# A change to a kernel

A Trainium2 kernel in Tile. Each change is traced through the code before it is run; then its result is given, and at the end why.

## The inputs

From the reference program:

~~~python
D_MODEL = 1024
BATCH = 1
SEQ = 256
DEPTH = 1
GRID_W = 64
CTX_LEN = 256
N_MIXERS = 4
N_MOD = 6
EPS = 1e-6
FFN_HIDDEN = -(-8 * D_MODEL // (3 * 256)) * 256
GLA_HEADS = 4
GLA_QK = D_MODEL // 2
GLA_VD = D_MODEL
GLA_DK = GLA_QK // GLA_HEADS
GLA_DV = GLA_VD // GLA_HEADS
GLA_RANK = 16
GLA_GATE_NORM = 16.0
GLA_CHUNK = 64
GLA_IN = 2 * GLA_QK + GLA_VD + D_MODEL + 2 * GLA_RANK
HY_SHORT = 3
HY_BANDS = 16
HY_EMB = 1 + 2 * HY_BANDS
HY_FILTER_DIM = 64
HY_DECAY_TARGET = 1e-2
HY_FAST_DECAY = 0.3
HY_SLOW_DECAY = 1.5
ML_HEADS = 4
ML_INNER = 2 * D_MODEL
ML_DH = ML_INNER // ML_HEADS
ML_BLOCK = 4
ML_NBLOCKS = ML_INNER // ML_BLOCK
ML_CONV = 3
ML_CHUNK = 64
S5_GROUP = 16
S5_GROUPS = D_MODEL // S5_GROUP
S5_STATE = 64
S5_DT_MIN = 1e-3
S5_DT_MAX = 1e-1
N_GLA = (DEPTH + 3) // N_MIXERS
N_HY = (DEPTH + 2) // N_MIXERS
N_ML = (DEPTH + 1) // N_MIXERS
N_S5 = DEPTH // N_MIXERS
CHUNK = 64
A_HEADS = 8
A_DK = 128
A_DV = 128
A_CONV = 4
A_W = A_HEADS * A_DV
B_HEADS = 16
def setup_inputs(seed=0):
    out = dict(first_inputs(seed))
    for name, value in second_inputs(seed + 1).items():
        if name != "x":
            out[name + "_2"] = value
    return out
def setup_inputs(seed=0):
    import zlib
    import numpy as np
    out = dict(_drawn_inputs(seed))
    spreads = {}
    factors = {'gla_norm_g': 5.529,
     'b_ada_2': 3.086,
     'b_gate_2': 8.0,
     'a_log_2': 5.908,
     'norm_a_2': 8.0,
     'rel_bias_2': 5.005,
     'ln1_b_2': 2.781,
     'b_conv_ffn_2': 7.932,
     'ln2_b_2': 2.849}
    for name, (base, spread) in spreads.items():
        noise = np.random.default_rng([zlib.crc32(name.encode()), seed]).standard_normal(out[name].shape)
        drawn = base * np.exp(spread * noise) if base else spread * noise
        out[name] = jnp.asarray(drawn.astype(out[name].dtype))
    for name, factor in factors.items():
        out[name] = (out[name] * factor).astype(out[name].dtype)
    return out
~~~

## The kernel

This version passes the check below. Parts that the changes do not touch are left out, as marked.

~~~python
from contextlib import ExitStack
import concourse.bass as bass
import concourse.tile as tile
from concourse import mybir
from concourse._compat import with_exitstack
F32 = mybir.dt.float32
F32R = mybir.dt.float32r
I32 = mybir.dt.int32
ACT = mybir.ActivationFunctionType
ALU = mybir.AluOpType
AX = mybir.AxisListType
PSUM = bass.MemoryType.PSUM
T = 256
D = 1024
KT = D // 128
# ... lines 16 to 25 left out
        n += w
    return out, n
COLS, NCOLS = _table(("c", 16), ("modb", 48), ("ng0", 8), ("ng2", 8), ("glag", 2), ("c2", 8), ("adab", 48),
                     ("conva", 96), ("convf", 132), ("bconvf", 44), ("norma", 1), ("alog", 8), ("dtb", 8),
# ... lines 30 to 35 stand in the diff
        self.hi = [net.t([128, 2, T], "c2", dt=F32R) for _ in range(nk // 2)]
        self.lo = [net.t([128, 2, T], "c2", dt=F32R) for _ in range(nk // 2)]
    def h(self, k, s=slice(None)):
        return self.hi[k // 2][:, k % 2, s]
    def l(self, k, s=slice(None)):
        return self.lo[k // 2][:, k % 2, s]
def tok(t):
    return slice(t * 128, t * 128 + 128)
class Net:
    def __init__(self, ctx, tc, a, dump=None):
        self.tc, self.nc, self.a, self.dump = tc, tc.nc, a, dump or {}
        self.te, self.ve, self.sc, self.gp = tc.nc.tensor, tc.nc.vector, tc.nc.scalar, tc.nc.gpsimd
        self.sb = ctx.enter_context(tc.tile_pool(name="sb", bufs=1))
        self.ps = ctx.enter_context(tc.tile_pool(name="ps", bufs=1, space=PSUM))
        self.dram = ctx.enter_context(tc.tile_pool(name="dram", bufs=1, space=bass.MemoryType.DRAM))
        self.n = 0
        self.n_split = 0
        self.share = 0
        self.m = {}
        self.side = []
        self.tasks = []
    def t(self, shape, tag, bufs=1, dt=F32):
        self.n += 1
        return self.sb.tile(shape, dt, name=f"{tag}_{self.n}", tag=tag, bufs=TAGS.get(tag, bufs))
    def bank(self, shape=None, tag="aux", bufs=4):
        self.n += 1
        b = self.ps.tile([128, 512], F32, name=f"{tag}_{self.n}", tag=tag, bufs=bufs)
        if shape is None:
# ... lines 64 to 73 left out
    def out(self, name, ap):
        if name in self.dump:
            self.nc.sync.dma_start(out=self.dump[name], in_=ap)
    def consts(self):
# ... lines 78 to 90 left out
        self.after = self.t([128, 128], "after")
        sel(self.after, ones, -1, 1, -1, 128)
        self.before = self.t([128, 128], "before")
# ... lines 94 to 114 left out
        for s in (1, -1):
# ... lines 116 to 119 left out
            self.mask.append(m)
# ... lines 121 to 123 left out
    def row(self, name, c):
        o, w = ROWS[name]
        r = self.t([128, 512], "c2")
        self.gp.dma_start(out=r, in_=self.a["rows"][0:1, o + c * 512:o + c * 512 + 512].partition_broadcast(128))
        return r
    def power(self, m, n):
        r = self.t([128, n], f"rsr{n}", bufs=4)
        self.gp.tensor_tensor(out=r, in0=m, in1=self.mhalf[:, 0:n], op=ALU.pow)
        return r
    def rsqrt(self, ss, scale, eps, n):
        m = self.t([128, n], f"rsm{n}", bufs=4)
        self.ve.tensor_scalar(out=m, in0=ss, scalar1=scale, scalar2=eps, op0=ALU.mult, op1=ALU.add)
        return self.power(m, n)
    def sumsq(self, x, n, out):
        j = self.t([128, 512], "junk", bufs=2)
        self.sc.activation(out=j[:, 0:n], in_=x, func=ACT.Square, accum_out=out)
    def rms(self, halves):
        s2 = self.t([128, 2], "s2", bufs=4)
        for c in range(2):
            self.sumsq(halves[c], 512, s2[:, c:c + 1])
        ss = self.t([128, 1], "ss", bufs=4)
        self.ve.tensor_tensor(out=ss, in0=s2[:, 0:1], in1=s2[:, 1:2], op=ALU.add)
        return self.rsqrt(ss, 1.0 / D, EPS, 1)
    def sigmoid_small(self, x, n, tag):
        r = self.t([128, n], tag)
        self.sc.activation(out=r, in_=x, func=ACT.Exp, scale=-1.0)
        self.ve.tensor_scalar(out=r, in0=r, scalar1=1.0, scalar2=None, op0=ALU.add)
        self.ve.reciprocal(out=r, in_=r)
# ... lines 152 to 154 left out
        self.ve.tensor_tensor(out=r, in0=r, in1=x, op=ALU.mult)
# ... lines 156 to 160 left out
    def raw_tile(self, nk, n):
        return self.t([128, nk, n], "raw")
    def raw(self, w, k0, nk, *cols):
        r = self.raw_tile(nk, sum(n for _, n in cols))
        o = 0
        for c0, n in cols:
            self.nc.sync.dma_start(
                out=r[:, :, o:o + n], in_=w[k0 * 128:(k0 + nk) * 128, c0:c0 + n].rearrange("(k p) n -> p k n", p=128))
            o += n
        return r
    def split(self, r):
        h = self.t(list(r.shape), "wh", dt=F32R)
        self.sc.copy(out=h, in_=r)
        l = self.t(list(r.shape), "wl", dt=F32R)
        self.n_split += 1
        eng = self.gp if self.share and self.n_split % self.share == 0 else self.ve
        eng.tensor_tensor(out=l, in0=r, in1=h.bitcast(F32), op=ALU.subtract)
        return h, l
    def plan(self):
        a = self.a
        out = []
        def cols(w, *first, n=512):
            for c in first:
                step = 4 if n == 512 else 8
                out.append([(w, k, step, (c, n)) for k in range(0, KT, step)])
        def rows(w, nk):
            first = nk % 4
            for k0, n in ([(0, first)] if first else []) + [(k, 4) for k in range(first, nk, 4)]:
                out.append([(w, k0, n, (c, 512)) for c in (0, 512)])
        def pairs(w):
            for c in range(0, FF, 256):
                out.append([(w, k, 4, (c, 256), (FF + c, 256)) for k in (0, 4)])
# ... lines 193 to 195 left out
        rows(a["gla_w_out"], KT)
        pairs(a["ffn_w_in"])
        rows(a["ffn_w_out"], KF)
# ... lines 199 to 206 left out
        cols(w, *(b + 3 * D + 512 * c for c in (2, 3, 0, 1)))
        rows(a["w_branch_b"], KT)
        rows(a["w_branch_a"], KT)
        rows(a["w_o"], KT)
# ... lines 211 to 216 stand in the diff
        blocks = []
        for w, k0, nk, *c in self.chunks[len(self.loaded)]:
            r = self.raw(w, k0, nk, *c)
            if r.shape[2] < 512:
                blocks.append((k0, c[0][0], *self.split(r)))
# ... lines 222 to 232 stand in the diff
            while q:
                try:
                    next(q[0])
                    break
                except StopIteration:
                    q.pop(0)
    def drain(self, q):
        while q:
            self.tick()
    def mm3(self, out, sh, sl, mh, ml, first, last):
        te = self.te
        te.matmul(out=out, lhsT=sh, rhs=mh, start=first, stop=False)
        te.matmul(out=out, lhsT=sh, rhs=ml, start=False, stop=False)
        te.matmul(out=out, lhsT=sl, rhs=mh, start=False, stop=last)
    def token_block(self, p, block, x, tt, nk=KT):
        k0, _, h, l = block
        s = tok(tt)
        for i in range(h.shape[1]):
            k = k0 + i
            self.mm3(p, x.h(k, s), x.l(k, s), h[:, i, :], l[:, i, :], k == 0, k == nk - 1)
    def by_token(self, blocks, x, n=512, apart=False):
        ps = [self.bank([128, n], "mm") for _ in range(2)]
        for t, b in ([(t, b) for t in range(2) for b in blocks] if apart else
                     [(t, b) for b in blocks for t in range(2)]):
            self.token_block(ps[t], b, x, t)
            if t or apart:
                self.tick()
        return ps
    def by_channel(self, p, blocks, x, c, m=128):
        for k0, _, h, l in blocks:
            for i in range(h.shape[1]):
                k = k0 + i
                self.mm3(p, h[:, i, c:c + m], l[:, i, c:c + m], x.h(k), x.l(k), k == 0, k == KT - 1)
    def channel_banks(self, blocks, x):
        te = self.te
        ps = [self.bank([128, 2, T], "mm") for _ in range(2)]
        for k0, _, h, l in blocks:
            for i in range(h.shape[1]):
                k = k0 + i
                for n in range(4):
                    c = slice(n * 128, n * 128 + 128)
                    p, j = ps[n // 2], n % 2
                    te.matmul(out=p[:, j, :], lhsT=h[:, i, c], rhs=x.h(k), start=k == 0 and j == 0, stop=False)
                    te.matmul(out=p[:, j, :], lhsT=h[:, i, c], rhs=x.l(k), start=False, stop=False)
                    te.matmul(out=p[:, j, :], lhsT=l[:, i, c], rhs=x.h(k), start=False,
                              stop=k == KT - 1 and j == 1)
            self.tick()
        return ps
    def channel_banks_by_token(self, blocks, x):
        out = [self.bank([128, 2, T]) for _ in range(2)]
        for t, p in enumerate(self.by_token(blocks, x, apart=True)):
            u = self.t([128, 512], "c2")
            self.sc.copy(out=u, in_=p)
            for i in range(4):
# ... lines 287 to 296 stand in the diff
                    [(b, t) for t in range(2) for b in blocks]
            for b, t in order:
                self.token_block(p[t][b[1] // 512], b, x, t, nk)
                if k == nk or t:
                    self.tick()
        for tt in range(2):
            finish(tt, p[tt])
    def modulated(self, xn, A, B, x, tt):
        s = tok(tt)
        for b in range(2):
            p = self.bank([128, 4, 128])
            tmp = self.t([128, 4, 128], "hT", bufs=3)
            for i in range(4):
                self.te.transpose(out=p[:, i, :], in_=xn[b][:, i * 128:(i + 1) * 128], identity=self.ident)
            for i in range(4):
# ... lines 312 to 314 left out
                self.ve.tensor_scalar(out=tmp[:, i, :], in0=p[:, i, :], scalar1=A[:, k:k + 1],
                                      scalar2=B[:, k:k + 1], op0=ALU.mult, op1=ALU.add)
# ... lines 317 to 320 left out
    def transposed(self, y, x, b, tt, scale):
        s = tok(tt)
# ... lines 323 to 331 left out
    def mods_first(self):
        nc, te, ve = self.nc, self.te, self.ve
        w = self.a["mod_w"]
        cs = self.cs = self.silu_small(self.col("c"), 16, "silc")
        ch = self.t([128, 16], "csh", dt=F32R)
        ve.tensor_copy(out=ch, in_=cs)
        cl = self.t([128, 16], "csl", dt=F32R)
        ve.tensor_tensor(out=cl, in0=cs, in1=ch.bitcast(F32), op=ALU.subtract)
        rows = [self.bank([2, 512], "mm") for _ in range(4)]
        for k in range(KT):
            r = self.raw_tile(4, 512)
# ... lines 343 to 351 stand in the diff
            (self.sc.copy if j % 2 else ve.tensor_copy)(out=r, in_=rows[j])
            for c in range(4):
                te.transpose(out=p[:, 4 * j + c, :], in_=r[:, c * 128:(c + 1) * 128], identity=self.ident[0:2, 0:2])
        b = self.col("modb")[:, 0:16]
        g = self.col("ng0")
        self.AB0 = []
        for z in range(2):
            A = self.t([128, 8], f"A0{z}")
            B = self.t([128, 8], f"B0{z}")
            ve.tensor_tensor(out=B, in0=p[:, 0:8, z], in1=b[:, 0:8], op=ALU.add)
            ve.tensor_tensor(out=A, in0=p[:, 8:16, z], in1=b[:, 8:16], op=ALU.add)
            ve.scalar_tensor_tensor(out=A, in0=A, scalar=1.0, in1=g, op0=ALU.add, op1=ALU.mult)
            self.AB0.append((A, B))
    def mod_unit(self, w, c0, cs, step):
        acc = self.t([128, 512], "c2")
        for k0 in (0, 4):
            r = self.raw(w, k0, 4, (c0, 512))
            for i in range(4):
                k = k0 + i
                c = cs[:, k * step:k * step + 1]
                if k == 0:
                    self.ve.tensor_scalar(out=acc, in0=r[:, i, :], scalar1=c, scalar2=None, op0=ALU.mult)
                else:
                    self.ve.scalar_tensor_tensor(out=acc, in0=r[:, i, :], scalar=c, in1=acc,
                                                 op0=ALU.mult, op1=ALU.add)
        return acc
    def mod_col(self, w, j, cs, step, bias, tag):
        m = self.t([128, 8], tag)
        for u in range(2):
            acc = self.mod_unit(w, j * D + u * 512, cs, step)
# ... lines 382 to 385 left out
            self.ve.tensor_tensor(out=m[:, c], in0=p, in1=bias[:, 8 * j + 4 * u:8 * j + 4 * u + 4], op=ALU.add)
            yield
        self.m[tag] = m
    def mod_row(self, w, j, cs, step, bias, tag, gain=None):
        g = []
        for u in range(2):
            acc = self.mod_unit(w, j * D + u * 512, cs, step)
# ... lines 393 to 395 left out
            self.ve.tensor_tensor(out=r, in0=p, in1=r, op=ALU.add)
            if gain:
                self.gp.tensor_tensor(out=r, in0=r, in1=self.row(gain, u), op=ALU.mult)
            g.append(r)
            yield
        self.m[tag] = g
    def bg(self, n=1):
        for _ in range(n):
            while self.side:
                try:
                    next(self.side[0])
                    break
                except StopIteration:
                    self.side.pop(0)
    def need(self, *tags):
        for tag in tags:
            while tag not in self.m:
                self.bg()
    def start_side(self):
        w, b = self.a["mod_w"], self.col("modb")
        c2 = self.silu_small(self.col("c2"), 8, "silc2")
        w2, b2 = self.a["w_ada"], self.col("adab")
        self.side = [
            self.mod_row(w, 2, self.cs, 2, "modb2", "g1", "ng1"),
            self.mod_col(w, 3, self.cs, 2, b, "sh1"), self.mod_col(w, 4, self.cs, 2, b, "sc1"),
            self.mod_row(w, 5, self.cs, 2, "modb5", "g2", "ng3"),
# ... lines 422 to 426 left out
    def scale_col(self, tag, gain=None):
        self.need(tag)
        A = self.t([128, 8], "A" + tag)
        if gain is None:
            self.ve.tensor_scalar(out=A, in0=self.m[tag], scalar1=1.0, scalar2=None, op0=ALU.add)
# ... lines 432 to 442 stand in the diff
            ve.tensor_scalar(out=xn, in0=xin[c], scalar1=r, scalar2=None, op0=ALU.mult)
            p = self.bank([128, 4, 128])
            for i in range(4):
# ... lines 446 to 452 stand in the diff
            for j in range(2):
                k = 2 * i + j
                self.sc.activation(out=x.h(k), in_=u[:, j, :], func=ACT.Identity,
                                   scale=A[:, k:k + 1], bias=B[:, k:k + 1])
                self.ve.tensor_scalar(out=u[:, j, :], in0=u[:, j, :], scalar1=A[:, k:k + 1],
                                      scalar2=B[:, k:k + 1], op0=ALU.mult, op1=ALU.add)
            self.ve.tensor_tensor(out=x.lo[i], in0=u, in1=x.hi[i].bitcast(F32), op=ALU.subtract)
        return x
    def log_decays(self, p, g, z):
        te, ve, sc, gp = self.te, self.ve, self.sc, self.gp
        a = self.t([33, T], "glr", bufs=2)
        gp.memset(a[32:33, :], 1.0)
        sc.copy(out=a[0:32, :], in_=p)
        for t in range(2):
            for d in range(2):
                yield
                p = self.bank()
                te.matmul(out=p, lhsT=a[:, tok(t)], rhs=self.wg[d])
# ... lines 471 to 476 left out
    def context_keys(self, g, kc, kend):
        te, ve, sc = self.te, self.ve, self.sc
        for t in range(2):
            for d in range(2):
                yield
# ... lines 482 to 490 left out
                kend[d, t] = x
    def gla_scores(self, g, q, k, qm, diag, off):
        te, ve, sc, gp = self.te, self.ve, self.sc, self.gp
        km, E = {}, {}
        for t in range(2):
            both = []
            for d in range(2):
                qm[d, t] = self.t([128, 4, 128], "c2")
                km[d, t] = self.t([128, 4, 128], "c2")
                E[d, t] = self.t([128, 3, 4], "ecol", bufs=4)
                last = 127 if d == 0 else 0
                for i in range(2):
                    yield
# ... lines 504 to 508 left out
                    eq = self.t([128, 2, 130], "eq", bufs=2)
                    ek = self.t([128, 2, 128], "ek", bufs=2)
                    sc.activation(out=eq, in_=p, func=ACT.Exp, scale=1.0 / 16)
                    sc.activation(out=ek, in_=p[:, :, 0:128], func=ACT.Exp, scale=-1.0 / 16)
                    ve.tensor_tensor(out=qm[d, t][:, hs, :], in0=eq[:, :, 0:128], in1=q[i][:, :, tok(t)], op=ALU.mult)
                    ve.tensor_tensor(out=km[d, t][:, hs, :], in0=ek, in1=k[i][:, :, tok(t)], op=ALU.mult)
# ... lines 515 to 518 left out
                yield
                p = self.bank([128, 4, 128])
                for h in range(4):
                    te.matmul(out=p[:, h, :], lhsT=km[d, t][:, h, :], rhs=qm[d, t][:, h, :])
# ... lines 523 to 525 left out
                both.append(x)
            gp.tensor_tensor(out=both[0], in0=both[0], in1=both[1], op=ALU.add)
            diag.append(both[0])
        for d in range(2):
            t0, t1 = (0, 1) if d == 0 else (1, 0)
            yield
            def scale(v, t, n):
                ve.tensor_tensor(out=v, in0=v, in1=self.wide(E[d, t][:, n, :], 128), op=ALU.mult)
            scale(km[d, t0], t0, 1)
            scale(qm[d, t0], t0, 0)
            scale(qm[d, t1], t1, 0)
            yield
# ... lines 538 to 558 stand in the diff
            p = self.bank([128, 2, 256])
            for i in range(2):
# ... lines 561 to 567 stand in the diff
            r2 = self.rsqrt(ss, 1.0 / 256, EPS, 2)
            for i in range(2):
                u = y[t, c][:, i * 256:(i + 1) * 256]
                ve.scalar_tensor_tensor(out=u, in0=p[:, i, :], scalar=r2[:, i:i + 1], in1=u,
                                        op0=ALU.mult, op1=ALU.mult)
            yield
            p = self.bank([128, 4, 128])
            s = tok(t)
            for i in range(4):
                te.transpose(out=p[:, i, :], in_=y[t, c][:, i * 128:(i + 1) * 128], identity=self.ident)
            for i in range(4):
                k = 4 * c + i
                gc = gcol[:, i % 2:i % 2 + 1]
                sc.activation(out=yT.h(k, s), in_=p[:, i, :], func=ACT.Copy, scale=gc)
                ve.scalar_tensor_tensor(out=yT.l(k, s), in0=p[:, i, :], scalar=gc,
# ... lines 583 to 595 stand in the diff
        for d in range(2):
            gp.dma_start(out=self.wg[d], in_=self.a["gla_gate"][:, d * 512:(d + 1) * 512])
# ... lines 598 to 604 stand in the diff
            side.append(self.log_decays(p, g, z))
        b = self.take()
        qk = []
        for n, s in enumerate((1.0, 128.0 ** -0.5)):
            if n:
                b = self.take()
            u = []
            for p in self.channel_banks(b, xl):
                u.append(self.t([128, 2, T], "c2"))
# ... lines 614 to 620 stand in the diff
                    sc.copy(out=kc[-1], in_=p)
        side.append(self.context_keys(g, kc, kend))
        side.append(self.gla_scores(g, qk[1], qk[0], qm, diag, off))
        for c in range(2):
            for t, p in enumerate(self.by_token(self.take(), xl)):
# ... lines 626 to 644 stand in the diff
        for c in range(2):
            y = self.t([128, 512], "c2")
            self.ve.scalar_tensor_tensor(out=y, in0=p[c], scalar=r, in1=g[c], op0=ALU.mult, op1=ALU.mult)
            self.ve.tensor_tensor(out=self.x[tt][c], in0=self.x[tt][c], in1=y, op=ALU.add)
    def ffn_up(self, x, act):
        out = X(self, KF)
        for c in range(KF // 2):
            b = self.take()
            ps = self.channel_banks(b, x) if c else self.channel_banks_by_token(b, x)
# ... lines 654 to 657 left out
    def first(self):
        ve = self.ve
        y = self.gla()
        A = self.scale_col("sc1", self.col("ng2"))
        self.need("g1", "sh1")
        x = X(self, KT)
        def finish(tt, p):
            self.add_normed(tt, p, self.m["g1"])
            for c in range(2):
                self.out(f"lat1{tt}{c}", self.x[tt][c])
            r = self.rms(self.x[tt])
            xn = [self.t([128, 512], "c2") for _ in range(2)]
# ... lines 670 to 676 stand in the diff
            ve.tensor_tensor(out=s, in0=s, in1=u, op=ALU.mult)
            return s
        s = self.ffn_up(x, act)
        self.need("g2", "sh2")
        A2 = self.scale_col("sc2")
        x2 = X(self, KT)
        def finish2(tt, p):
            self.add_normed(tt, p, self.m["g2"])
            for c in range(2):
                self.out(f"lat2{tt}{c}", self.x[tt][c])
            self.modulated(self.x[tt], A2, self.m["sh2"], x2, tt)
        self.project(s, KF, finish2)
        return x2
    def delta_gates(self, ps):
        ve, sc, te = self.ve, self.sc, self.te
        ea = self.t([128, 8], "ea")
        sc.activation(out=ea, in_=self.col("alog"), func=ACT.Exp)
        G = []
        for t in range(2):
            ba = self.t([128, 16], "ba", bufs=2)
            ve.tensor_copy(out=ba, in_=ps[t])
            beta = self.sigmoid_small(ba[:, 0:8], 8, f"beta{t}")
            a = self.t([128, 8], f"a{t}")
            ve.tensor_tensor(out=a, in0=ba[:, 8:16], in1=self.col("dtb"), op=ALU.add)
            u = self.t([128, 8], "sp_u", bufs=2)
            sc.activation(out=u, in_=a, func=ACT.Abs)
            sc.activation(out=u, in_=u, func=ACT.Exp, scale=-1.0)
            z = self.t([128, 8], "sp_z", bufs=2)
            ve.tensor_scalar(out=z, in0=u, scalar1=2.0, scalar2=None, op0=ALU.add)
            ve.reciprocal(out=z, in_=z)
            ve.tensor_tensor(out=z, in0=z, in1=u, op=ALU.mult)
            w = self.t([128, 8], "sp_w", bufs=2)
            ve.tensor_tensor(out=w, in0=z, in1=z, op=ALU.mult)
            p = self.t([128, 8], "sp_p", bufs=2)
            ve.tensor_scalar(out=p, in0=w, scalar1=1.0 / 15, scalar2=1.0 / 13, op0=ALU.mult, op1=ALU.add)
            for n in (11, 9, 7, 5, 3, 1):
                ve.tensor_tensor(out=p, in0=p, in1=w, op=ALU.mult)
                ve.tensor_scalar(out=p, in0=p, scalar1=1.0 / n, scalar2=None, op0=ALU.add)
            ve.tensor_tensor(out=p, in0=p, in1=z, op=ALU.mult)
            ve.tensor_scalar(out=a, in0=a, scalar1=0.0, scalar2=None, op0=ALU.max)
            ve.scalar_tensor_tensor(out=p, in0=p, scalar=2.0, in1=a, op0=ALU.mult, op1=ALU.add)
            g = self.t([128, 8], f"dg{t}")
            ve.scalar_tensor_tensor(out=g, in0=p, scalar=-1.0, in1=ea, op0=ALU.mult, op1=ALU.mult)
            half = self.t([128, 8], f"hb{t}")
            ve.tensor_scalar(out=half, in0=beta, scalar1=0.5, scalar2=None, op0=ALU.mult)
            x = dict(g=g, beta=beta, half=half)
            p = self.bank([128, 2, 8])
            te.matmul(out=p[:, 0, :], lhsT=self.upto, rhs=g)
            te.matmul(out=p[:, 1, :], lhsT=self.after, rhs=g)
            e = self.t([128, 2, 8], f"de{t}")
            sc.activation(out=e, in_=p, func=ACT.Exp)
            nb = self.t([128, 8], f"nb{t}")
            ve.scalar_tensor_tensor(out=nb, in0=e[:, 0, :], scalar=-1.0, in1=beta, op0=ALU.mult, op1=ALU.mult)
            x.update(eb=e[:, 0, :], end=e[:, 1, :], nb=nb)
            G.append(x)
        return G
    def conv_a(self, p, i):
        ve, sc = self.ve, self.sc
        w = self.col("conva")
        y = self.t([128, 2, T], "c2")
        for j in range(2):
            o = 4 * (i + j)
            sc.activation(out=y[:, j, :], in_=p[:, j, :], func=ACT.Copy, scale=w[:, o + 3:o + 4])
            for d in (1, 2, 3):
                ve.scalar_tensor_tensor(out=y[:, j, d:], in0=p[:, j, :T - d], scalar=w[:, o + 3 - d:o + 4 - d],
                                        in1=y[:, j, d:], op0=ALU.mult, op1=ALU.add)
        th = self.t([128, 2, T], "c2")
        sc.activation(out=th, in_=y, func=ACT.Tanh, scale=0.5)
        ve.scalar_tensor_tensor(out=y, in0=th, scalar=1.0, in1=y, op0=ALU.add, op1=ALU.mult)
        return y
    def head_T(self, y, hg, t):
        p = self.bank([128, 4, 128])
        for i in range(4):
            self.te.transpose(out=p[:, i, :], in_=y[2 * hg + i // 2][:, i % 2, tok(t)], identity=self.ident)
        return p
    def delta_keys(self, k, hg, t, G, K):
        ve, sc, te, gp = self.ve, self.sc, self.te, self.gp
        p = self.head_T(k, hg, t)
        ss = self.t([128, 4], "kss", bufs=2)
# ... lines 756 to 759 left out
        ve.tensor_tensor(out=kn, in0=p, in1=self.wide(r, 128), op=ALU.mult)
        gs = self.t([128, 4, 128], "c2")
        for i in range(4):
            h = 4 * hg + i
            gp.tensor_scalar(out=gs[:, i, :], in0=self.after, scalar1=G["g"][:, h:h + 1], scalar2=None, op0=ALU.mult)
        yield
# ... lines 766 to 769 left out
        sc.copy(out=kT, in_=p)
        p = self.bank([128, 4, 128])
        te.matmul(out=p, lhsT=self.upto, rhs=gs)
        dec = self.t([128, 4, 128], "c2")
        sc.activation(out=dec, in_=p, func=ACT.Exp)
        gp.affine_select(out=dec, in_=dec, pattern=[[0, 4], [-1, 128]], compare_op=ALU.is_ge, fill=0.0,
                         base=0, channel_multiplier=1)
        yield
        p = self.each(kT, kT)
        A = gs
        for i in range(4):
            h = 4 * hg + i
            ve.scalar_tensor_tensor(out=A[:, i, :], in0=p[:, i, :], scalar=G["beta"][:, h:h + 1], in1=dec[:, i, :],
# ... lines 783 to 785 left out
        yield
# ... lines 787 to 790 left out
        sc.copy(out=AT, in_=p)
        K[hg, t] = dict(kn=kn, kT=kT, dec=dec, AT=AT)
    def delta_solve(self, K):
        ve, gp = self.ve, self.gp
        while len(K) < 4:
            yield
# ... lines 797 to 802 left out
        yield
        yield
        u = self.t([128, 64], "sU", bufs=2)
# ... lines 806 to 814 left out
        ve.tensor_copy(out=Tt, in_=Tm.rearrange("p i j -> p j i"))
# ... lines 816 to 824 left out
        ve, sc, te, gp = self.ve, self.sc, self.te, self.gp
        while (hg, t) not in K or not self.blocks:
# ... lines 827 to 853 left out
        self.ve.tensor_tensor(out=bv[hg, t], in0=p, in1=self.wide(G["half"][:, 4 * hg:4 * hg + 4], 128), op=ALU.mult)
        yield
    def delta_scores(self, q, hg, t, K, sT):
        te = self.te
        while (hg, t) not in K:
# ... lines 859 to 864 left out
        self.ve.tensor_tensor(out=s, in0=p, in1=s, op=ALU.mult)
# ... lines 866 to 870 left out
        self.sc.copy(out=sT[hg, t], in_=p)
    def query_norms(self, q, hg, qss):
# ... lines 873 to 882 left out
        for t in range(2):
            self.ve.tensor_scalar(out=qss[t][:, 4 * hg:4 * hg + 4], in0=p[:, t, :], scalar1=128 * EPS,
                                  scalar2=128 * EPS * 4 * EPS, op0=ALU.mult, op1=ALU.add)
# ... lines 886 to 890 left out
    def delta_out(self, q, K, bv, sT, hg, G, qss, o):
        ve, sc = self.ve, self.sc
        while not all("U" in K.get((hg, t), ()) and (hg, t) in bv and (hg, t) in sT for t in range(2)):
            yield
        hs = slice(4 * hg, 4 * hg + 4)
        vn = self.t([128, 4, 128], "c2")
        sc.copy(out=vn, in_=self.each(K[hg, 0]["U"], bv[hg, 0]))
        kd = K[hg, 0]["kn"]
        self.gp.tensor_tensor(out=kd, in0=kd, in1=self.wide(G[0]["end"][:, hs], 128), op=ALU.mult)
        yield
        S = self.t([128, 4, 128], "c2")
        sc.copy(out=S, in_=self.each(kd, vn))
        for t in range(2):
            if t:
                yield
                p = self.each(K[hg, 1]["kT"], S)
                r = bv[hg, 1]
                for i in range(4):
                    ve.scalar_tensor_tensor(out=r[:, i, :], in0=p[:, i, :], scalar=G[1]["nb"][:, 4 * hg + i:4 * hg + i + 1],
                                            in1=r[:, i, :], op0=ALU.mult, op1=ALU.add)
                yield
# ... lines 912 to 914 left out
                for i in range(4):
                    self.te.matmul(out=p[:, i, :], lhsT=q[2 * hg + i // 2][:, i % 2, tok(1)], rhs=S[:, i, :])
                qs = self.t([128, 4, 128], "c2")
                ve.tensor_tensor(out=qs, in0=p, in1=self.wide(G[1]["eb"][:, hs], 128), op=ALU.mult)
                yield
            p = self.each(sT[hg, t], vn)
            ot = self.t([128, 4, 128], "c2")
            if t:
                ve.tensor_tensor(out=ot, in0=p, in1=qs, op=ALU.add)
            else:
                sc.copy(out=ot, in_=p)
            ms = self.t([128, 4], "oms", bufs=2)
            for i in range(4):
                self.sumsq(ot[:, i, :], 128, ms[:, i:i + 1])
            m = self.t([128, 4], "omm", bufs=2)
            ve.scalar_tensor_tensor(out=m, in0=ms, scalar=1.0 / 128, in1=qss[t][:, hs], op0=ALU.mult, op1=ALU.add)
# ... lines 931 to 933 left out
    def delta_gated(self, o, z, nw, t, hg, xa):
        while (t, hg) not in o:
            yield
        y = o[t, hg].rearrange("p a b -> p (a b)")
        self.gp.tensor_tensor(out=y, in0=y, in1=z, op=ALU.mult)
        yield
        self.out(f"oz{t}{hg}", y)
        self.transposed(y, xa, hg, t, nw)
    def attention(self, qT, kT, v, half, t, x):
        ve, sc, te = self.ve, self.sc, self.te
        nk = t + 1
        n = 128 * nk
        nh = 4 // nk
        o = self.t([128, 8, 64], "c2")
        for hs in ([h0 + 2 * i for i in range(nh)] for h0 in (0, 1, 4, 5)[:2 * nk]):
# ... lines 949 to 951 left out
            yield
            p = self.bank([128, nh, n])
            ps = slice(64 * (hs[0] % 2), 64 * (hs[0] % 2) + 64)
            for i, h in enumerate(hs):
                c = h // 2
                te.matmul(out=p[:, i, :], lhsT=qT[c // 2][ps, c % 2, tok(t)], rhs=kT[c // 2][ps, c % 2, 0:n])
            ve.scalar_tensor_tensor(out=b, in0=p, scalar=0.125, in1=b, op0=ALU.mult, op1=ALU.add)
            mx = self.t([128, nh], f"amax{nh}", bufs=2)
            ve.tensor_reduce(out=mx, in_=b, axis=AX.X, op=ALU.max, negate=True)
            sm = self.t([128, nh], f"asum{nh}", bufs=2)
# ... lines 962 to 965 left out
            yield
            p = self.bank([128, 4, 128])
            for i in range(nh):
                for k in range(nk):
                    te.transpose(out=p[:, i * nk + k, :], in_=b[:, i, k * 128:(k + 1) * 128], identity=self.ident)
            e = self.t([128, 4, 128], "c2")
            sc.copy(out=e, in_=p)
            yield
            p = self.bank([128, nh, 64])
            for i, h in enumerate(hs):
                for k in range(nk):
                    te.matmul(out=p[:, i, :], lhsT=e[:, i * nk + k, :], rhs=v[k][:, h * 64:(h + 1) * 64],
                              start=k == 0, stop=k == nk - 1)
            ve.tensor_tensor(out=o[:, hs[0]:hs[-1] + 1:2, :], in0=p, in1=self.wide(sm, 64), op=ALU.mult)
        yield
# ... lines 981 to 983 left out
    def layer_norm(self, x):
        ve = self.ve
        st = self.t([128, 2, 6], "bnst", bufs=2)
        for c in range(2):
            ve.bn_stats(out=st[:, c, :], in_=x[c])
        mv = self.t([128, 2], "bnmv", bufs=2)
        ve.bn_aggr(out=mv, in_=st)
# ... lines 991 to 993 left out
    def residual(self, tt, p, g):
        for c in range(2):
            y = self.t([128, 512], "c2")
            self.ve.tensor_tensor(out=y, in0=p[c], in1=g[c], op=ALU.mult)
            self.ve.scalar_tensor_tensor(out=self.x[tt][c], in0=self.x[tt][c], scalar=ALPHA, in1=y,
                                         op0=ALU.mult, op1=ALU.add)
    def second(self, x):
        ve, sc, te, gp = self.ve, self.sc, self.te, self.gp
# ... lines 1002 to 1006 left out
        self.dA = d[:, 0:128 * 128].rearrange("g (i j) -> g i j", i=128)
        self.dA_diag = bass.AP(tensor=d.tensor, offset=d.offset, ap=[[step, 128], [128, 16], [1, 16]])
        self.dT = [dram.tile([128, 256], F32, name=f"dT{n}") for n in range(2)]
        self.dT_rows = [d.rearrange("(g b) (i j) -> (b i) g j", b=8, i=16) for d in self.dT]
# ... lines 1011 to 1033 stand in the diff
            for t in range(2):
                (d0, d1)[t].append(self.delta_keys(k, hg, t, G[t], K))
        def queries(q, hg):
            self.q = q
            if hg == 0:
                d0.append(self.delta_solve(K))
            d1.append(self.query_norms(q, hg, qss))
            for t in range(2):
                d1.append(self.delta_scores(q, hg, t, K, sT))
        def values(v, hg):
            for t in range(2):
                d1.append(self.delta_values(v, hg, t, G[t], bv))
            if hg:
                for hg in range(2):
                    for t in range(2):
                        (d0, d1)[t].append(self.delta_levels(hg, t, K))
                for hg in range(2):
                    (d0, d1)[hg].append(self.delta_out(self.q, K, bv, sT, hg, G, qss, o))
        qkv(1, keys)
        qkv(0, queries)
        qkv(2, values)
        xb = X(self, KT)
        for half in range(2):
# ... lines 1057 to 1068 stand in the diff
                (at0, at1)[t].append(self.attention(*qk, vb, half, t, xb))
        gate_z(1, False)
        xa = X(self, KT)
        for c in range(2):
            for t in range(2):
                (d0, d1)[t].append(self.delta_gated(o, zs[t, c], nw, t, c, xa))
# ... lines 1075 to 1081 stand in the diff
                th[t, c] = u
        def gated(n):
            def finish(t, p):
                for c in range(2):
                    u = th[t, 2 * n + c]
                    ve.scalar_tensor_tensor(out=u, in0=u, scalar=1.0, in1=p[c], op0=ALU.add, op1=ALU.mult)
            return finish
        self.drain(at0)
        self.drain(at1)
        self.project(xb, KT, gated(1))
        self.drain(d0)
        self.drain(d1)
        self.project(xa, KT, gated(0))
        xm = X(self, KT)
        for t in range(2):
            for c in range(2):
                u = th[t, c]
                gp.tensor_tensor(out=u, in0=u, in1=th[t, 2 + c], op=ALU.add)
# ... lines 1100 to 1104 left out
        ve.tensor_scalar(out=B, in0=self.m["sc3"], scalar1=1.0, scalar2=None, op0=ALU.add)
        ve.tensor_tensor(out=B, in0=B, in1=self.col("ln1b"), op=ALU.mult)
        ve.tensor_tensor(out=B, in0=B, in1=self.m["sh3"], op=ALU.add)
        x2 = X(self, KT)
        def finish(tt, p):
            self.residual(tt, p, self.m["g3"])
            self.layer_norm(self.x[tt])
            self.modulated(self.x[tt], A, B, x2, tt)
        self.project(xm, KT, finish)
        for c in range(2):
            lg, lb = self.row("ln1g", c), self.row("ln1b", c)
            for tt in range(2):
                xc = self.x[tt][c]
                gp.tensor_tensor(out=xc, in0=xc, in1=lg, op=ALU.mult)
                gp.tensor_tensor(out=xc, in0=xc, in1=lb, op=ALU.add)
                self.out(f"x1{tt}{c}", xc)
        wc, bc = self.col("convf"), self.col("bconvf")
        def act(g, u, i):
            ys = []
            for z, p in ((0, g), (1, u)):
                y = self.t([128, 2, T], "c2")
                for j in range(2):
# ... lines 1127 to 1129 left out
                    for d in (1, 2):
                        ve.scalar_tensor_tensor(out=y[:, j, d:], in0=p[:, j, :T - d],
                                                scalar=wc[:, 3 * n + 2 - d:3 * n + 3 - d], in1=y[:, j, d:],
                                                op0=ALU.mult, op1=ALU.add)
                ys.append(y)
# ... lines 1135 to 1139 left out
        rows = [(self.row("ln2g", c), self.row("ln2b", c)) for c in range(2)]
        def finish2(tt, p):
            self.residual(tt, p, self.m["g4"])
            self.layer_norm(self.x[tt])
            for c in range(2):
                xc = self.x[tt][c]
                ve.tensor_tensor(out=xc, in0=xc, in1=rows[c][0], op=ALU.mult)
                ve.tensor_tensor(out=xc, in0=xc, in1=rows[c][1], op=ALU.add)
                self.nc.sync.dma_start(out=self.a["out"][tok(tt), c * 512:(c + 1) * 512], in_=xc)
        self.project(s, KF, finish2)
@with_exitstack
def block_kernel(ctx: ExitStack, tc: tile.TileContext, a, dump=None):
    n = Net(ctx, tc, a, dump)
# ... lines 1153 to 1155 left out
def layout(i):
# ... lines 1157 to 1169 left out
        "c2": col(i["c_2"][0]), "adab": col(adab), "conva": taps(i["conv_a_2"][0]),
# ... lines 1171 to 1174 left out
    rows = {
# ... lines 1176 to 1179 left out
    wg, bg = i["gla_w_gate"][0], i["gla_b_gate"][0]
    zero = np.zeros_like(wg[0])
    gate = np.concatenate([np.concatenate([wg[0], zero], axis=1), np.concatenate([zero, wg[1]], axis=1),
                           bg.reshape(1, -1)], axis=0)
# ... lines 1184 to 1188 left out
    levels.append(j // 16 == k // 16)
    out = {
        "cols": np.concatenate([cols[k] for k in COLS], axis=1),
        "rows": np.concatenate([rows[k] for k in ROWS]).reshape(1, -1),
# ... lines 1193 to 1195 left out
        "x": i["x"][0], "ctx": i["ctx"][0],
# ... lines 1197 to 1218 left out
~~~

## The check

Each version is built for the chip and then run in the instruction-level simulator with its race detector on. The run must end, and the outputs must be finite and agree with the reference within bounds. A version can fail by a data race, a semaphore race, a deadlock, NaN or inf, wrong values, a read of memory that it has not written, or a refusal by the build. The simulator fills memory that was never written with NaN and refuses most reads of bytes that still belong to an earlier tile. Tile gives a tile its slot at its first write; tiles of one tag take their slots in the order in which the code first writes them, while other ready work may be reordered; a deadlock over slots is found when the kernel is built.

## Change 1, to the kernel above

~~~diff
--- before.py
+++ after.py
@@ -30,6 +30,7 @@
                      ("ln1g", 8), ("ln1b", 8))
 ROWS, NROWS = _table(("modb2", D), ("modb5", D), ("ng1", D), ("ng3", D), ("adab2", D), ("adab5", D),
                      ("ln1g", D), ("ln1b", D), ("ln2g", D), ("ln2b", D), ("bgate", 2 * D))
+RATES = (1, 0.4, 0.2, 1)
 TAGS = {"c2": 51, "raw": 4, "wh": 5, "wl": 5}
 class X:
     def __init__(self, net, nk):
@@ -211,6 +212,7 @@
         pairs(a["w_up"])
         rows(a["w_down"], KF)
         self.chunks, self.loaded, self.pos = out, [], 0
+        self.rate, self.credit = 0, 0
     def load_chunk(self):
         if len(self.loaded) == len(self.chunks):
             return
@@ -222,11 +224,14 @@
             else:
                 blocks += [(k0 + j, c[0][0], *self.split(r[:, j:j + 2, :])) for j in range(0, nk, 2)]
         self.loaded.append(blocks)
-    def take(self, side=1):
-        while len(self.loaded) <= self.pos + 1 < len(self.chunks) + 1 and len(self.loaded) < len(self.chunks):
+    def take(self):
+        while len(self.loaded) < min(self.pos + 2, len(self.chunks)):
             self.load_chunk()
         self.pos += 1
-        self.bg(side)
+        self.credit += self.rate
+        while self.credit >= 1:
+            self.bg()
+            self.credit -= 1
         return self.loaded[self.pos - 1]
     def tick(self):
         for q in list(self.tasks):
@@ -287,10 +292,12 @@
                 self.te.transpose(out=out[i // 2][:, i % 2, tok(t)], in_=u[:, i * 128:(i + 1) * 128],
                                   identity=self.ident)
         return out
-    def project(self, x, nk, finish):
+    def project(self, x, nk, finish, wait={}):
         p = [[self.bank([128, 512], "mm") for _ in range(2)] for _ in range(2)]
         k = 0
         while k < nk:
+            if k in wait:
+                self.drain(wait[k])
             blocks = self.take()
             k += sum(b[2].shape[1] for b in blocks) // 2
             order = [(b, t) for b in blocks for t in range(2)] if k < nk else \
@@ -343,9 +350,13 @@
             nc.sync.dma_start(out=r.rearrange("p a b -> p (a b)"), in_=w[k * 128:(k + 1) * 128, 0:2048])
             ks = slice(2 * k, 2 * k + 2)
             for j in (0, 2):
-                h, l = self.split(r[:, j:j + 2, :])
+                h, l = self.split(r[:, j:j + 2, :]) if k % 2 else (None, None)
                 for i in range(2):
-                    self.mm3(rows[j + i], ch[:, ks], cl[:, ks], h[:, i, :], l[:, i, :], k == 0, k == KT - 1)
+                    if k % 2:
+                        self.mm3(rows[j + i], ch[:, ks], cl[:, ks], h[:, i, :], l[:, i, :], False, k == KT - 1)
+                    else:
+                        te.matmul(out=rows[j + i], lhsT=cs[:, ks], rhs=r[:, j + i, :], start=k == 0, stop=False)
+            yield
         p = self.bank([128, 16, 2])
         for j in range(4):
             r = self.t([2, 512], "c2")
@@ -432,11 +443,8 @@
         else:
             self.ve.scalar_tensor_tensor(out=A, in0=self.m[tag], scalar=1.0, in1=gain, op0=ALU.add, op1=ALU.mult)
         return A
-    def normed_T(self, src, tt, buf):
+    def normed_T(self, xin, tt, buf):
         ve = self.ve
-        xin = [self.t([128, 512], "c2") for _ in range(2)]
-        for c in range(2):
-            self.nc.scalar.dma_start(out=xin[c], in_=src[tok(tt), c * 512:(c + 1) * 512])
         r = self.rms(xin)
         for c in range(2):
             xn = self.t([128, 512], "c2")
@@ -446,7 +454,6 @@
                 self.te.transpose(out=p[:, i, :], in_=xn[:, i * 128:(i + 1) * 128], identity=self.ident)
             for j in range(2):
                 ve.tensor_copy(out=buf[2 * c + j][:, :, tok(tt)], in_=p[:, 2 * j:2 * j + 2, :])
-        return xin
     def modulated_T(self, buf, A, B):
         x = X(self, KT)
         for i, u in enumerate(buf):
@@ -538,21 +545,21 @@
             off.append(self.t([128, 4, 128], "c2"))
             sc.copy(out=off[d], in_=self.each(km[d, t0], qm[d, t1]))
             scale(qm[d, t1], t0, 2)
-    def gla_heads(self, c, kend, vc, v, qm, diag, off, y, yT):
-        te, ve, sc = self.te, self.ve, self.sc
-        S = []
+    def gla_states(self, c, kend, vc, S):
         for i in range(2):
             h = 2 * c + i
             p = self.bank([128, 2, 256])
             for d in range(2):
                 for t in range(2):
-                    te.matmul(out=p[:, d, :], lhsT=kend[d, t][:, h * 128:(h + 1) * 128],
-                              rhs=vc[t][:, i * 256:(i + 1) * 256], start=t == 0, stop=t == 1)
-            S.append(self.t([128, 2, 256], "c2"))
-            ve.tensor_copy(out=S[i], in_=p)
+                    self.te.matmul(out=p[:, d, :], lhsT=kend[d, t][:, h * 128:(h + 1) * 128],
+                                   rhs=vc[t][:, i * 256:(i + 1) * 256], start=t == 0, stop=t == 1)
+            S[h] = self.t([128, 2, 256], "c2")
+            self.ve.tensor_copy(out=S[h], in_=p)
             for d in range(2):
-                self.out(f"s{d}{h}", S[i][:, d, :])
-            yield
+                self.out(f"s{d}{h}", S[h][:, d, :])
+            yield
+    def gla_heads(self, c, S, v, qm, diag, off, y, yT):
+        te, ve, sc = self.te, self.ve, self.sc
         gcol = self.col("glag")
         for t in range(2):
             ss = self.t([128, 2], "ss2", bufs=2)
@@ -561,7 +568,7 @@
                 h = 2 * c + i
                 vs = slice(i * 256, i * 256 + 256)
                 terms = [(diag[t][:, h, :], v[t][:, vs]), (off[1 - t][:, h, :], v[1 - t][:, vs])]
-                terms += [(qm[d, t][:, h, :], S[i][:, d, :]) for d in range(2)]
+                terms += [(qm[d, t][:, h, :], S[h][:, d, :]) for d in range(2)]
                 for n, (l, r) in enumerate(terms):
                     te.matmul(out=p[:, i, :], lhsT=l, rhs=r, start=n == 0, stop=n == 3)
                 self.sumsq(p[:, i, :], 256, ss[:, i:i + 1])
@@ -583,13 +590,27 @@
                                         in1=yT.h(k, s).bitcast(F32), op0=ALU.mult, op1=ALU.subtract)
     def gla(self):
         sc, gp = self.sc, self.gp
-        self.x = []
-        raws = []
+        nc = self.nc
         bufs = [[self.t([128, 2, T], "c2") for _ in range(4)] for _ in range(2)]
-        self.x = [self.normed_T(self.a["x"], t, bufs[0]) for t in range(2)]
-        self.mods_first()
+        xin = {}
+        mods = self.mods_first()
+        for k in range(KT):
+            if k in (1, 2, 6, 7):
+                z, t = k // 4, k % 4 - (1 if k < 4 else 2)
+                src = self.a["ctx" if z else "x"]
+                xin[z, t] = [self.t([128, 512], "c2") for _ in range(2)]
+                for c in range(2):
+                    nc.sync.dma_start(out=xin[z, t][c], in_=src[tok(t), c * 512:(c + 1) * 512])
+            next(mods)
+            if k in (3, 4):
+                self.normed_T(xin[0, k - 3], k - 3, bufs[0])
         for t in range(2):
-            self.normed_T(self.a["ctx"], t, bufs[1])
+            self.normed_T(xin[1, t], t, bufs[1])
+        next(mods, None)
+        self.x = [xin[0, t] for t in range(2)]
+        self.load_chunk()
+        self.load_chunk()
+        self.rate = RATES[0]
         xl, xc = (self.modulated_T(bufs[z], *self.AB0[z]) for z in range(2))
         self.start_side()
         self.wg = [self.t([33, 512], "c2") for _ in range(2)]
@@ -598,7 +619,7 @@
         side = []
         self.tasks = [side]
         g, kend, qm, diag, off, y = {}, {}, {}, [], [], {}
-        b = self.take(0)
+        b = self.take()
         for z, x in ((0, xl), (1, xc)):
             p = self.bank([32, T], "mm")
             self.by_channel(p, b, x, 0, m=32)
@@ -614,7 +635,6 @@
                 sc.mul(out=u[-1], in_=p, mul=s)
             qk.append(u)
             if n == 0:
-                self.bg()
                 kc = []
                 for p in self.by_token(b, xc):
                     kc.append(self.t([128, 512], "c2"))
@@ -626,19 +646,19 @@
                 y[t, c] = self.t([128, 512], "c2")
                 sc.activation(out=y[t, c], in_=p, func=ACT.Silu)
         yT = X(self, KT)
+        S = {}
         for c in range(2):
             b = self.take()
-            vv = []
             for x in (xc, xl):
                 u = []
                 for p in self.by_token(b, x):
                     u.append(self.t([128, 512], "c2"))
                     sc.copy(out=u[-1], in_=p)
-                vv.append(u)
-                self.bg()
-            self.drain(side)
-            side.append(self.gla_heads(c, kend, *vv, qm, diag, off, y, yT))
-        self.drain(side)
+                if x is xc:
+                    self.bg(RATES[3])
+                    side.append(self.gla_states(c, kend, u, S))
+                else:
+                    side.append(self.gla_heads(c, S, u, qm, diag, off, y, yT))
         return yT
     def add_normed(self, tt, p, g):
         r = self.rms(p)
@@ -670,7 +690,8 @@
             for c in range(2):
                 ve.tensor_scalar(out=xn[c], in0=self.x[tt][c], scalar1=r, scalar2=None, op0=ALU.mult)
             self.modulated(xn, A, self.m["sh1"], x, tt)
-        self.project(y, KT, finish)
+        self.project(y, KT, finish, {4: self.tasks[0]})
+        self.rate = RATES[1]
         def act(g, u, _):
             s = self.t([128, 2, T], "c2")
             self.sc.activation(out=s, in_=g, func=ACT.Silu)
@@ -1011,23 +1032,24 @@
         self.blocks = []
         d0, d1, at0, at1 = [], [], [], []
         self.tasks = [d0, d1, at0, at1]
+        self.rate = RATES[2]
         nw = self.t([128, 1], "nw")
         ve.tensor_scalar(out=nw, in0=self.col("norma"), scalar1=0.5, scalar2=None, op0=ALU.mult)
         zs = {}
         def gate_z(c, early):
-            for t, p in enumerate(self.by_token(self.take(0), x, apart=early)):
+            for t, p in enumerate(self.by_token(self.take(), x, apart=early)):
                 z = self.t([128, 512], "c2")
                 sc.activation(out=z, in_=p, func=ACT.Tanh, scale=0.5)
                 ve.scalar_tensor_tensor(out=z, in0=z, scalar=1.0, in1=p, op0=ALU.add, op1=ALU.mult)
                 zs[t, c] = z
         gate_z(0, True)
-        G = self.delta_gates(self.by_token(self.take(0), x, 16))
+        G = self.delta_gates(self.by_token(self.take(), x, 16))
         K, bv, sT, o = {}, {}, {}, {}
         qss = [self.t([128, 8], f"qss{t}") for t in range(2)]
         def qkv(n, then):
             y = []
             for c in range(2):
-                for b, p in enumerate(self.channel_banks(self.take(0), x)):
+                for b, p in enumerate(self.channel_banks(self.take(), x)):
                     y.append(self.conv_a(p, n * 8 + c * 4 + b * 2))
                 then(y, c)
         def keys(k, hg):
@@ -1057,12 +1079,12 @@
             qk = []
             for n in range(2):
                 y = []
-                for p in self.channel_banks(self.take(0), x):
+                for p in self.channel_banks(self.take(), x):
                     y.append(self.t([128, 2, T], "c2"))
                     sc.copy(out=y[-1], in_=p)
                 qk.append(y)
             vb = []
-            for p in self.by_token(self.take(0), x):
+            for p in self.by_token(self.take(), x):
                 vb.append(self.t([128, 512], "c2"))
                 sc.copy(out=vb[-1], in_=p)
             for t in range(2):
@@ -1075,7 +1097,7 @@
         th = {}
         for c in (2, 3, 0, 1):
             r = self.row("bgate", c)
-            for t, p in enumerate(self.by_token(self.take(0), x)):
+            for t, p in enumerate(self.by_token(self.take(), x)):
                 u = self.t([128, 512], "c2")
                 ve.tensor_tensor(out=u, in0=p, in1=r, op=ALU.add)
                 sc.activation(out=u, in_=u, func=ACT.Tanh, scale=0.5)
~~~

### Trace

**Step 1. Hunks in order.**
- `RATES = (1, 0.4, 0.2, 1)`: constants.
- `plan`: adds `self.rate`, `self.credit`.
- `take`: loses its argument and runs `bg()` by credit. The load condition is rewritten.
- `project`: gains `wait`, a dict of queues drained when `k` matches.
- `mods_first`: becomes a generator. Even `k` uses one fp32 matmul; odd `k` uses `mm3` with first False. Four "mm" banks, tags "raw", "wh", "wl".
- `normed_T`: takes loaded tiles and returns nothing.
- `gla_heads`: the state part moves to `gla_states`, with `S` keyed by `h`.
- `gla`: input DMAs go on sync between steps of `mods`. Two chunks are loaded early. Both `drain(side)` calls and one `bg()` go.
- `first`: `project(y, KT, finish, {4: self.tasks[0]})`, then rate 0.4.
- `second`: rate 0.2, `take(0)` becomes `take()`.

**Step 2. `take`.** The old loop runs while `len(loaded) <= pos + 1` and chunks remain; the new one while `len(loaded) < min(pos + 2, len(chunks))`. At pos 0 both want 2 chunks. Same condition.

**Step 3. `mods_first` as generator.** Eight `next(mods)` calls run k=0..7 and each stops at the yield. `next(mods, None)` then runs the tail that fills `AB0`, before `modulated_T` reads it. Start flag: k=0 gives `start=k == 0` True for each of the four banks. k=1 passes False, k=2 passes False, and k=7 (odd) closes with stop. Each group has its own bank, so no start clears another's bits. The fp32 operands `cs[:, ks]` [128,2] and `r[:, j + i, :]` [128,512] lie in SBUF and match in dtype; the output is 512 fp32, one bank. `normed_T` between the steps uses "aux" banks, not the four "mm" ones. Clean.

**Step 4. Input tiles.** k=1 gives (0,0), k=2 gives (0,1), k=6 gives z=1, t=2-2=0, k=7 gives (1,1). `normed_T(xin[0, k - 3])` at k=3 and 4 follows its loads. The ctx pair is read after the loop. `self.x` is set from `xin[0, t]`. Every read follows its write.

**Step 5. Early `load_chunk` twice.** Do the splits need slots that only later work frees? "wh" has 5 slots. A 512-wide `cols` chunk has two raws of `nk` 4, each split into two blocks: 4 "wh". The gate chunk is used whole by `by_channel(..., m=32)`; its plan line is left out, but an `n` below 512 has step 8 and gives 1 block. That sums to 5, and a slot wait would still not hold back ready work of another tag.

**Step 6. `S`.** `gla_states` writes `S[h]`, h=2c+i, for i=0,1. It is queued before `gla_heads` of the same c, so `S[h]` exists when `terms` is built.

**Step 7. Side generators.** `bg` now runs less often. `need("g1", "sh1")`, `scale_col` and `need("g2", "sh2")` catch up in the first half. The calls for "sc3", "g3" and "g4" stand in lines left out, so nothing is concluded from them.

**Step 8. The removed drains: what finishes `yT`?** Formerly `self.drain(side)` before `return yT` made all writers of `yT` come first in the trace. Now only `tick` and `{4: ...}` do. `project` reads at its first trip, k=0: 0 is not in `wait`, so nothing is drained there. That trip reads `x.h(0)` to `x.h(3)`, written by `gla_heads` with c=0 (`k = 4 * c + i`). The question is whether ticks alone complete c=0.

Ticks from the moment `context_keys` and `gla_scores` are queued: `by_token` without `apart` ticks once per block, when t=1. A 512-wide chunk has 4 blocks.
- two gate outputs (`Silu`): 4+4 = 8
- values c=0: xc 4, xl 4, total 16
- values c=1: xc 4, xl 4, total 24

So 24 ticks come before `return yT`. `take`, `need` and `scale_col` do not tick.

Yields needed, counting printed ones only:
- `context_keys`: 2×2 = 4
- `gla_scores`: per (t,d) two in the `i` loop and one after, 12; then two per d, 4; total 16
- `gla_states` c=0: 2
- `gla_heads` c=0: one per t, between the normalisation and the transposes: 2

One tick is one yield per queue; a finished generator is popped and the next resumed in that tick. Ticks 1–4 are `context_keys`, 5–20 `gla_scores`, 21–22 `gla_states`. Tick 23 runs `gla_heads` t=0 up to its yield. Tick 24 writes `yT` tok(0) and runs t=1 up to its yield. Tick 25 would write `yT` tok(1).

The `log_decays` generators come earlier: 8 printed yields against 12 ticks (channel banks 4, kc 4, channel banks 4). They leave no credit, because an empty queue wastes its ticks. Yields in left-out lines could only delay the heads further.

**Step 9. First trip of `project`.** `take()` returns 4 blocks, (0,c=0), (2,c=0), (0,c=512), (2,c=512), and k becomes 4. As 4 < 8, the order is `(b, t) for b in blocks for t in range(2)`. Block 0, t=0 reads `yT.h(0..1, tok(0))`, written at tick 24. The tick needs `k == nk or t`, so none runs. Block 0, t=1 then reads `yT.h(0, tok(1))` and `yT.l(0, tok(1))`. Their writer, `sc.activation(out=yT.h(k, s), ...)` with t=1, belongs to tick 25, which comes only after this read.

Could dependency tracking cure this? Dependencies follow traced accesses, and a write traced later is ordered after the read, not before it. The drain at k=4 comes a whole chunk too late for c=0. It covers only c=1, whose tiles `yT.h(4..7)` are read after it.

**Step 10. Effect.** `yT.hi[0]` has its slot from the tok(0) write, but its tok(1) columns, 128 to 255 of each half, hold nothing of this tile: NaN fill or an earlier "c2" tile's bytes. Nothing masks them, since the matmul accumulates them into `p[1][0]`.

**Step 11. Other places.** `side` is `self.tasks[0]`, so the k=4 drain empties the right list before `second` replaces `self.tasks`. The c2 total with `gla_states` alive longer cannot be formed, as several allocations are in omitted lines; a slot deadlock remains only possible. `bg(RATES[3])` passes 1, a legal range.

**Step 12. Weighing.** The early read follows from trace order and holds on every schedule: 24 ticks are available and 25 are needed. A slot shortage at build is possible but unsupported. The version is expected to fail by a read of unwritten columns of `yT` in the first trip of `project`.

Verdict before the run: it reads memory that it has not written, or goes out of bounds (chance of passing: 9 in 100).

### Result

The version read memory that it had not written, or went out of bounds.

~~~text
RuntimeError: Attempt to read data for sbuf tensor c2_268_1210 (id: 228) accessed memory that's potentially conflicting with
  - c2_208_961 (line 60, id: 181)
~~~

## Trying a fix

Steps 8 and 9 found this. Tile c2_268, likely one of yT, is read while its bytes still belong to c2_208, both allocated at line 60. The repair must trace every head of c=0 before yT is returned, leaving the heads of c=1 for the drain at k=4.

~~~diff
--- before.py
+++ after.py
@@ -659,4 +659,6 @@
                     side.append(self.gla_states(c, kend, u, S))
                 else:
+                    if c:
+                        self.drain(side)
                     side.append(self.gla_heads(c, S, u, qm, diag, off, y, yT))
         return yT
~~~

The drain at c=1 finishes both token halves of yT.h(0) to yT.h(3) before project reads them. It also runs gla_states of c=1, whose two c2 tiles are then written a little earlier; the finished heads release their inputs earlier too, so the 51 slots should suffice. The drain at k=4 still covers yT.h(4) to yT.h(7). The remaining risk is a second fault that the first one hid, in lines left out. Chance of passing: 86 in 100.

The patched version passed the check.

The run confirms that the added order is enough for the check; the patched version was not run on a chip. The patch cures the fault. It traces the rest of the `gla_heads` of c=0 before `project`, and also `gla_states` of c=1, whose results the first trip does not need. The try's "before yT is returned" is stricter than the rule: the heads of c=0 must be traced before the first read in `project`, so a drain at k=0 there would serve as well. No second place shows.

## Why change 1 failed

What decides the case is that Tile takes its dependencies from code order: a read is held only for writes traced before it. Before the change, `self.drain(side)` stood before `return yT`, so all the writers of `yT` were traced first. By the code, a chip would multiply stale bytes and give wrong sums (not run).

The trace in hindsight. The forecast was right, by the real cause. Step 8 decided it; 24 available against 25 needed recounts correctly on the printed yields, and step 9's order of blocks holds. Step 1 is false in "one `bg()` go": two `self.bg()` calls go and `self.bg(RATES[3])` comes in. Step 7's "`bg` now runs less often" holds in sum over the printed calls, but not everywhere: in `second`, the calls that were `take(0)` ran none, and they now run it at a rate of 0.2. Step 5 rested partly on a left-out plan line and a guess about slot waits. The result shows that the build got past slot allocation, so step 11's slot deadlock did not occur in the failing version, nor in the patched version.

To carry over. When a drain before a consumer is replaced by ticks or a later wait, count the ticks against the yields of the generator that writes the data and of all that stand before it in its queue, and check that the wait comes before the first read, the k=0 trip included.
